# A change to a kernel

A Trainium2 kernel in Tile. Each change is traced through the code before it is run; then its result is given, and at the end why.

## The inputs

From the reference program:

~~~python
D_MODEL = 2048
BATCH = 1
SEQ = 256
DEPTH = 1
EPS = 1e-6
SSM_D_INNER = 2 * D_MODEL
SSM_HEAD_DIM = 64
SSM_N_HEADS = SSM_D_INNER // SSM_HEAD_DIM
SSM_N_GROUPS = 8
SSM_HEADS_PER_GROUP = SSM_N_HEADS // SSM_N_GROUPS
SSM_D_STATE = 128
SSM_CONV = 4
SSM_CHUNK = 128
SSM_CONV_DIM = SSM_D_INNER + 2 * SSM_N_GROUPS * SSM_D_STATE
SSM_PROJ = SSM_D_INNER + SSM_CONV_DIM + SSM_N_HEADS
GDN_N_HEADS = 16
GDN_HEAD_K = 128
GDN_HEAD_V = 256
GDN_KEY_DIM = GDN_N_HEADS * GDN_HEAD_K
GDN_VAL_DIM = GDN_N_HEADS * GDN_HEAD_V
GDN_CONV = 4
GDN_CHUNK = 64
GDN_CONV_DIM = 2 * GDN_KEY_DIM + GDN_VAL_DIM
GDN_PROJ = GDN_CONV_DIM + GDN_VAL_DIM + 2 * GDN_N_HEADS
N_BRANCHES = 2
GATE_PROJ = N_BRANCHES * D_MODEL
IN_PROJ = SSM_PROJ + GDN_PROJ + GATE_PROJ
PEER_HEADS = 8
PEER_N_KEYS = 128
PEER_N_EXPERTS = PEER_N_KEYS * PEER_N_KEYS
PEER_D_KEY = 256
PEER_HALF = PEER_D_KEY // 2
PEER_TOPK = 16
PEER_TOKEN_BLOCK = 128
kernel_name = "hybrid_ssd_gdn_peer_block"
~~~

The reference program's inputs, by name, type and shape:

~~~text
x: float32 [1, 256, 2048]
mix_norm_w: float32 [1, 2048]
w_in: float32 [1, 2048, 26720]
gate_b: float32 [1, 2, 2048]
ssm_conv_w: float32 [1, 4, 6144]
ssm_conv_b: float32 [1, 6144]
ssm_dt_bias: float32 [1, 64]
ssm_a_log: float32 [1, 64]
ssm_d: float32 [1, 64]
ssm_norm_w: float32 [1, 4096]
gdn_conv_w: float32 [1, 4, 8192]
gdn_dt_bias: float32 [1, 16]
gdn_a_log: float32 [1, 16]
gdn_norm_w: float32 [1, 256]
w_branch_ssm: float32 [1, 4096, 2048]
w_branch_gdn: float32 [1, 4096, 2048]
w_out: float32 [1, 2048, 2048]
ffn_norm_w: float32 [1, 2048]
peer_w_q: float32 [1, 2048, 2048]
peer_sub_keys: float32 [1, 8, 2, 128, 128]
peer_u: float32 [1, 16384, 2048]
peer_v: float32 [1, 16384, 2048]
final_norm_w: float32 [2048]
~~~

## The kernel

This version passes the check below. Parts that the changes do not touch are left out, as marked.

~~~python
from contextlib import ExitStack
import numpy as np
import concourse.bass as bass
import concourse.tile as tile
from concourse import mybir
F = mybir.dt.float32
FR = mybir.dt.float32r
F16 = mybir.dt.float16
U32 = mybir.dt.uint32
AF = mybir.ActivationFunctionType
OP = mybir.AluOpType
PSUM = bass.MemoryType.PSUM
DRAM = bass.MemoryType.DRAM
D = 2048
T = 256
EPS = 1e-6
NH = 16
NG = 8
GSCALE = 32768.0
SSM_BASE = 0
GDN_BASE = 10304
GATE_BASE = 22624
# ... lines 23 to 28 left out
    def bc(g):
        return [(b + 128 * g, 128), (c + 128 * g, 128)]
# ... lines 31 to 64 left out
class Stream:
    def __init__(self, tc, nc, ctx, units, raw_bufs, cut_bufs):
        self.nc, self.units = nc, units
        self.pr = ctx.enter_context(tc.tile_pool(name="wraw", bufs=raw_bufs))
        self.pc = ctx.enter_context(tc.tile_pool(name="wcut", bufs=cut_bufs))
        self.raw_bufs, self.ahead = raw_bufs, cut_bufs - 1
        self.raw, self.cut = {}, {}
        self.nl = self.ns = self.nu = 0
    def load(self, upto=10 ** 9):
        while self.nl < min(len(self.units), upto, self.ns + self.raw_bufs):
            ap, n = self.units[self.nl]
            t = self.pr.tile([128, 1024], F, name="raw")
            self.nc.sync.dma_start(t[:, :n], ap)
            self.raw[self.nl] = (t, n)
            self.nl += 1
    def split(self):
        t, n = self.raw.pop(self.ns)
        hi = self.pc.tile([128, 1024], FR, name="whi")
        lo = self.pc.tile([128, 1024], FR, name="wlo")
        step = n if self.ns else n // 2
        for c in range(0, n, step):
            s = slice(c, c + step)
            self.nc.scalar.activation(hi[:, s], t[:, s], AF.Copy)
            self.nc.vector.tensor_tensor(lo[:, s], t[:, s], hi[:, s].bitcast(F), op=OP.subtract)
        self.cut[self.ns] = (hi, lo)
        self.ns += 1
        self.load()
    def next(self):
        u = self.nu
        self.nu += 1
        while self.ns < len(self.units) and self.ns <= u + self.ahead:
            self.split()
        return self.cut.pop(u)
class Clock:
    FIXED = {"PE": 0.0, "DVE": 0.16, "Activation": 0.2, "Pool": 0.55, "SP": 0.0}
    EACH = {"PE": 0.00168, "DVE": 0.00105, "Activation": 0.00083, "Pool": 0.0019, "SP": 0.0}
    def __init__(self, nc):
        self.t = {e: 0.0 for e in self.FIXED}
        self.ready, self.last, self.now = {}, 0.0, 0.0
        nc.push_inst_callback(self.record)
    def record(self, inst):
        e = str(inst.engine).split(".")[-1]
        e = {"ACT": "Activation", "POOL": "Pool"}.get(e, e)
        if e not in self.t or not inst.outs:
            return
        out, ins = inst.outs[0], [i for i in inst.ins if hasattr(i, "bass_ap")]
        if not hasattr(out, "bass_ap"):
            return
        n = 1
        for _, c in list(out.ap)[1:]:
            n *= c
        start = max([self.t[e], self.t["PE"]] + [self.through(i) for i in ins])
        if "DMA" in type(inst).__name__:
            if e == "SP":
                return
            self.t[e] = start + 0.1
            end = start + 4.5
        elif e == "PE":
            fast = "float32r" in str(ins[0].dtype) or "float16" in str(ins[0].dtype)
            end = start + (n * 0.000417 + 0.0133 if fast else n * (0.00085 if inst.is_transpose else self.EACH[e]))
            self.t[e] = end
        else:
            end = start + self.FIXED[e] + n * self.EACH[e]
            self.t[e] = end
        end += 0.2
        name, span = self.place(out)
        self.ready.setdefault(name, {})[span] = end
        self.last = max(self.last, end)
    def place(self, a):
        ap = list(a.ap)
        lo = a.bass_ap.offset % ap[0][0] if ap[0][0] else 0
        return a.bass_ap.tensor.name, (lo, lo + 1 + sum((c - 1) * s for s, c in ap[1:]))
    def through(self, a):
        name, (lo, hi) = self.place(a)
        return max([t for (l, h), t in self.ready.get(name, {}).items() if l < hi and lo < h], default=0.0)
    def behind(self):
        return max(self.t["DVE"], self.t["Activation"]) - self.t["PE"]
    def all_through(self):
        return max(self.t["DVE"], self.t["Activation"]) + 0.2
class Background:
    def __init__(self, clock, backlog=2.5):
        self.q, self.clock, self.backlog = [], clock, backlog
    def add(self, gen):
        e = [gen, self.clock.all_through(), False, None]
        self.q.append(e)
        return e
    def _run(self, e):
        self.clock.last = 0.0
        try:
            w = next(e[0])
            e[3] = w if callable(w) else None
            e[1] = 0.0 if w == 0 else self.clock.last
        except StopIteration:
            e[2] = True
            self.q.remove(e)
    def _may(self, e):
        if e[3] is not None:
            if not e[3]():
                return False
            e[3] = None
            e[1] = self.clock.all_through()
        return e[1] <= self.clock.t["PE"]
    def step(self):
        for _ in range(2):
            if self.clock.behind() > self.backlog:
                return
            for e in self.q:
                if self._may(e):
                    self._run(e)
                    break
            else:
                return
    def force(self):
        for e in self.q:
            if e[3] is None or e[3]():
                e[3] = None
                self._run(e)
                break
    def drain(self, es):
        while not all(e[2] for e in es):
            may = [e for e in self.q if e[3] is None or e[3]()]
            e = min(may, key=lambda e: (max(e[1], self.clock.t["PE"]), e not in es))
            e[3] = None
            self._run(e)
def bc_ap(ap, n, parts=128):
    return bass.AP(tensor=ap.tensor, offset=ap.offset, ap=[[0, parts], [1, n]])
def block(ctx, tc, nc, I, out, dbg=None):
    cp = ctx.enter_context(tc.tile_pool(name="consts", bufs=1))
    T16 = ctx.enter_context(tc.tile_pool(name="act", bufs=4))
    big = ctx.enter_context(tc.tile_pool(name="big", bufs=4, space=PSUM))
    psp = ctx.enter_context(tc.tile_pool(name="psp", bufs=4, space=PSUM))
    dram = ctx.enter_context(tc.tile_pool(name="dram", bufs=1, space=DRAM))
    V, S, G, PE = nc.vector, nc.scalar, nc.gpsimd, nc.tensor
    order = schedule()
    tiles = in_proj_tiles()
    wide = {}
    units = []
    def add_units(name, off, count, n):
        src = I[name]
        for u in range(count):
            units.append((bass.AP(tensor=src.tensor, offset=src.offset + off + u * 128 * n,
                                  ap=[[n, 128], [1, n]]), n))
    off = 0
    for o in order:
        if o[0] == "in":
# ... lines 210 to 212 left out
            off += D * w
        else:
            add_units("w_" + o[1], o[2] * 512 * D, 8, 1024)
    add_units("w_out", 0, 32, 1024)
# ... lines 217 to 221 left out
    def big_tile():
        return big.tile([128, 512], F, name="acc")
    def ps_tile():
        return psp.tile([128, 512], F, name="pst")
    half = cp.tile([128, 2], F, name="half")
    V.memset(half[:, 0:1], -0.5)
    V.memset(half[:, 1:2], 0.5)
    warm = cp.tile([128, 1], F, name="warm")
    S.activation(warm, half[:, 0:1], AF.Exp)
    cst = cp.tile([128, 5 * 128], F, name="cst")
    ident, triu, bigm, ones, iota = (cst[:, 128 * i:128 * (i + 1)] for i in range(5))
    norms = cp.tile([128, 32], F, name="norms")
    S.dma_start(norms, I["norms"])
    w1, w2 = norms[:, 0:16], norms[:, 16:32]
    cols = cp.tile([128, 530], F, name="cols")
# ... lines 237 to 239 left out
    rows = cp.tile([128, 240], F, name="rows")
    xs = T16.tile([128, 2, D], F, name="t16")
    strm = Stream(tc, nc, ctx, units, 4, 3)
    first = ExitStack()
    xt = first.enter_context(tc.tile_pool(name="first", bufs=1)).tile([128, 16, T], F, name="xt")
    for n, (k0, k1) in enumerate(((0, 2), (2, 4), (4, 8), (8, 12), (12, 16))):
        nc.sync.dma_start(xt[:, k0:k1, :], I["xt"][:, k0:k1, :])
        strm.load(n + 1)
    bg = Background(Clock(nc))
    def halve():
        V.tensor_scalar(cols[:, 0:496], cols[:, 0:496], 0.5, None, op0=OP.mult)
    def power(dst, src, which, n):
        G.tensor_tensor(dst, src, half[:, which:which + 1].to_broadcast([128, n]), op=OP.pow)
    def tr(dst, src):
        PE.transpose(dst, src, ident)
    def row_scale(r, m, parts):
        V.tensor_reduce(m, parts, axis=mybir.AxisListType.X, op=OP.add)
        V.tensor_scalar(m, m, 1.0 / D, EPS, op0=OP.mult, op1=OP.add)
        power(r, m, 0, 2)
    xh = T16.tile([128, 16, T], FR, name="t16")
    xl = T16.tile([128, 16, T], FR, name="t16")
    sqp = cp.tile([128, 2, 4], F, name="sqp")
    junk = cp.tile([128, 512], F, name="junk")
    def split_t(hi, lo, src, scale):
        S.activation(hi, src, AF.Identity, scale=scale)
        V.scalar_tensor_tensor(lo, src, scale, hi.bitcast(F), op0=OP.mult, op1=OP.subtract)
    def x_part(k2):
        for k in (2 * k2, 2 * k2 + 1):
            split_t(xh[:, k, :], xl[:, k, :], xt[:, k, :], w1[:, k:k + 1])
    r1h = cp.tile([128, 2], F, name="r1h")
    q4 = cp.tile([128, 2], F, name="q4")
    r1 = cp.tile([128, 2], F, name="r1")
    def x_hook(k):
        if k == 0:
            x_part(2)
        if k % 2 and k // 2 + 3 < 8:
            x_part(k // 2 + 3)
        if k % 2 and k < 8:
            c = slice(k // 2 * 512, k // 2 * 512 + 512)
            nc.sync.dma_start(xs[:, :, c], I["x"][:, c].rearrange("(a p) c -> p a c", p=128))
# ... lines 280 to 284 left out
        if k == 15:
            nc.sync.dma_start(rows, bc_ap(I["rows"], 240))
            halve()
            m1 = cp.tile([128, 2], F, name="m1")
# ... lines 289 to 291 left out
    def x_square(n, tb):
        S.activation(junk, xs[:, tb, n * 512:(n + 1) * 512], AF.Square, accum_out=sqp[:, tb, n:n + 1])
# ... lines 294 to 296 left out
    accg = T16.tile([128, 2, D], F, name="t16")
    def product(lhs, nk, w, kpu, hook=None):
        ps = [big_tile() for _ in range(2)]
        for u in range(nk // kpu):
            hi, lo = strm.next()
            for a in range(kpu):
                k = u * kpu + a
                h_, l_ = hi[:, a * w:(a + 1) * w], lo[:, a * w:(a + 1) * w]
                for tb in range(2):
                    xa, xb = lhs(k, tb)
                    o = ps[tb][:, :w]
                    PE.matmul(o, xa, h_, start=k == 0, stop=False)
                    PE.matmul(o, xa, l_, start=False, stop=False)
                    PE.matmul(o, xb, h_, start=False, stop=k == nk - 1)
                if hook:
                    hook(k)
                bg.step()
        return ps
    def x_lhs(k, tb):
        return xh[:, k, tb * 128:(tb + 1) * 128], xl[:, k, tb * 128:(tb + 1) * 128]
    raw0 = cp.tile([128, 2, 352], F, name="raw0")
    dt = cp.tile([128, 2, 80], F, name="dt")
    acs = cp.tile([128, 2, 80], F, name="acs")
    ecs = cp.tile([128, 80], F, name="ecs")
    nec = cp.tile([128, 16], F, name="nec")
    toe = cp.tile([128, 80], F, name="toe")
    beta = cp.tile([128, 2, 16], F, name="beta")
    racs = dram.tile([80, 2, 128], F, name="racs")
    def small_gen():
        sm = raw0[:, :, 256:352]
        tmp = aux[:, 2].rearrange("p a b -> p (a b)")
        x_, e_, s_, s2, p_ = (tmp[:, 160 * i:160 * (i + 1)].rearrange("p (a b) -> p a b", a=2) for i in range(5))
        V.tensor_tensor(x_[:, :, :64], sm[:, :, :64], rows[:, None, 0:64].to_broadcast([128, 2, 64]), op=OP.add)
        V.tensor_tensor(x_[:, :, 64:], sm[:, :, 80:], rows[:, None, 64:80].to_broadcast([128, 2, 16]), op=OP.add)
        V.scalar_tensor_tensor(e_, x_, -1.0, x_, op0=OP.mult, op1=OP.max)
        S.activation(e_, e_, AF.Exp, scale=-1.0)
        S.activation(beta, sm[:, :, 64:80], AF.Tanh, scale=0.5)
        al = cp.tile([128, 80], F, name="al")
        S.activation(al, rows[:, 80:160], AF.Exp)
        V.tensor_scalar(beta, beta, 0.5, 0.5, op0=OP.mult, op1=OP.add)
        V.tensor_scalar(s_, e_, 2.0, None, op0=OP.add)
        V.reciprocal(s_, s_)
        V.tensor_tensor(s_, s_, e_, op=OP.mult)
        V.tensor_tensor(s2, s_, s_, op=OP.mult)
# ... lines 341 to 347 left out
        V.tensor_tensor(p_, p_, s_, op=OP.mult)
        V.scalar_tensor_tensor(dt, x_, 0.0, p_, op0=OP.max, op1=OP.add)
        V.scalar_tensor_tensor(x_, dt, -1.0, al[:, None, :].to_broadcast([128, 2, 80]), op0=OP.mult, op1=OP.mult)
        yield
        p = ps_tile()
        for tb in range(2):
            PE.matmul(p[:, tb * 80:(tb + 1) * 80], triu, x_[:, tb, :], start=True, stop=True)
        PE.matmul(p[:, 160:240], ones, x_[:, 0, :], start=True, stop=True)
        V.tensor_copy(acs, p[:, :160].rearrange("p (a b) -> p a b", a=2))
        V.tensor_tensor(toe, p[:, 160:240], acs[:, 0, :], op=OP.subtract)
        S.activation(ecs, acs[:, 1, :], AF.Exp)
        S.activation(toe, toe, AF.Exp)
# ... lines 360 to 362 left out
        for tb in range(2):
            tr(p[:80, tb * 128:(tb + 1) * 128], acs[:, tb, :])
        S.activation(aux[:80, 2, 0, :T], p[:80, :T], AF.Copy)
        S.dma_start(racs.rearrange("h a b -> h (a b)"), aux[:80, 2, 0, :T])
    mix = ExitStack()
    def conv(items, w, bias):
        for dst, src, c in items:
            S.activation(dst, src, AF.Identity, scale=w[:, c, 3:4], bias=0.0 if bias is None else bias[:, c:c + 1])
        for k in (2, 1, 0):
            s = 3 - k
            for dst, src, c in items:
                V.scalar_tensor_tensor(dst[:, s:], src[:, :T - s], w[:, c, k:k + 1], dst[:, s:], op0=OP.mult, op1=OP.add)
    def conv_silu(pool, src, nch, chunk_of, w, bias, dst):
        y = pool.tile([128, 4, T], F, name="t4", bufs=NT4[0])
# ... lines 377 to 384 left out
        th = pool.tile([128, 4, T], F, name="t4", bufs=NT4[0])
        for i0 in range(0, nch, 2):
            S.activation(th[:, i0:i0 + 2, :], y[:, i0:i0 + 2, :], AF.Tanh)
            V.scalar_tensor_tensor(dst[:, i0:i0 + 2, :], th[:, i0:i0 + 2, :], 1.0, y[:, i0:i0 + 2, :],
                                   op0=OP.add, op1=OP.mult)
    NT4 = [4]
    unread = []
    def input_tile():
        while len(unread) > 1:
            bg.force()
        unread.append(None)
        return mx.tile([128, 2, 512], F, name="t4", bufs=NT4[0])
    corners = [[dram.tile([2, 8, 2064], F, name=n + str(i)) for n in ("am", "ym")] for i in range(2)]
    def whole(m):
        return m.rearrange("c b e -> c (b e)")[:, :128 * 128].rearrange("c (p t) -> p c t", t=128)
    def diagonal(m, i):
        return m[i, :, :2048].rearrange("b (r t) -> b r t", t=128)[:, :, 0:16]
    def clear_corners():
        G.memset(accg[:, 0, :258], 0.0)
        for _, ym in corners:
            G.dma_start(ym.rearrange("a b e -> (a b e)").rearrange("(p e) -> p e", p=128), accg[:, 0, :258])
    def corner_inverses(am, ym):
        u, y, tm = (mx.tile([16, 16, 16], F, name=n, bufs=1) for n in ("cu", "cy", "ct"))
        for i in range(2):
            S.dma_start(u[8 * i:8 * i + 8], diagonal(am, i))
        G.memset(y, 0.0)
        G.memset(y.rearrange("p a b -> p (a b)")[:, 0:256:17], 1.0)
        yield
        for k in range(15, 0, -1):
            n = 16 - k
            V.tensor_tensor(tm[:, :k, :n], u[:, :k, k:k + 1].to_broadcast([16, k, n]),
                            y[:, k:k + 1, k:].to_broadcast([16, k, n]), op=OP.mult)
            V.tensor_tensor(y[:, :k, k:], y[:, :k, k:], tm[:, :k, :n], op=OP.subtract)
            if k in (13, 11, 9, 7, 4):
                yield 0
        yield
        for i in range(2):
            S.dma_start(diagonal(ym, i), y[8 * i:8 * i + 8])
        yield
    def gdn_gen(h, pt, zg, yref):
        if h > 2:
            yield lambda: h - 3 in past
        cT = mx.tile([128, 4, T], F, name="cT", bufs=3)
        yield from conv_silu(mx, lambda tb, i: pt[:, tb, i * 128:(i + 1) * 128], 4,
                             lambda i: (h, 16 + h, 32 + 2 * h, 33 + 2 * h)[i], gcw, None, cT)
        yield
        yield lambda: small_e[2] and live["dT"] < 2
        live["dT"] += 1
        dT = mx.tile([128, 2, 128], F, name="dT")
        S.dma_start(dT, racs[64 + h:65 + h].to_broadcast([128, 2, 128]))
        yield
        pv = ps_tile().rearrange("p (a b) -> p a b", a=2)
        for tb in range(2):
            for c in range(2):
                tr(pv[:, tb, c * 128:(c + 1) * 128], cT[:, 2 + c, tb * 128:(tb + 1) * 128])
        pk = ps_tile().rearrange("p (a b) -> p a b", a=4)
        w4 = mx.tile([128, 4], F, name="w4", bufs=3)
# ... lines 442 to 445 left out
        V.tensor_scalar(w4, w4, EPS, None, op0=OP.add)
        nk = mx.tile([128, 2], F, name="nk", bufs=3)
        power(nk, w4[:, 2:4], 1, 2)
        for tb in range(2):
            V.scalar_tensor_tensor(dT[:, tb, :], dT[:, tb, :], acs[:, tb, 64 + h:65 + h],
                                   bigm, op0=OP.subtract, op1=OP.add)
        S.activation(dT, dT, AF.Exp)
        kt = mx.tile([128, 128], F, name="kt", bufs=3)
        S.activation(kt, pk[:, 2, :], AF.Copy)
        cc = mx.tile([128, 4], F, name="cc", bufs=3)
        V.reciprocal(cc[:, 0:2], w4[:, 2:4])
# ... lines 457 to 461 left out
        for c in range(2):
            s = slice(c * 128, (c + 1) * 128)
            PE.matmul(pa[:, c, :, :], cT[:, 1, s], cT[:, 0:2, s], start=True, stop=True)
        vp = mx.tile([128, 2, 256], F, name="vp", bufs=3)
        for tb in range(2):
            S.activation(vp[:, tb, :], pv[:, tb, :], AF.Identity, scale=nk[:, tb:tb + 1])
        at = mx.tile([128, 2, 2, 128], F, name="at", bufs=3)
        V.tensor_tensor(at, pa, dT[:, :, None, :].to_broadcast([128, 2, 2, 128]), op=OP.mult)
        for c in range(2):
            V.tensor_scalar(at[:, c, 1, :], at[:, c, 1, :], cc[:, c:c + 1], None, op0=OP.mult)
        def level(l):
            b = mx.tile([128, 2, 128], F, name="lev", bufs=3)
            G.tensor_tensor(b, at[:, :, 1, :], masks[:, l - 4:l - 3, :].to_broadcast([128, 2, 128]), op=OP.mult)
            return b
        yield
        live["dT"] -= 1
        am, ym = corners[h % 2]
        S.dma_start(whole(am), at[:, :, 1, :])
        yield
        yield from corner_inverses(am, ym)
        b = level(4)
        xx = mx.tile([128, 2, 2, 128], F, name="xx", bufs=3)
        S.dma_start(xx[:, :, 1, :], whole(ym))
        yield
        for l in range(4, 7):
            pm = ps_tile().rearrange("p (a c b) -> p a c b", c=2, a=2)
            for c in range(2):
                tr(pm[:, 0, c, :], xx[:, c, 1, :])
            S.activation(xx[:, :, 0, :], pm[:, 0], AF.Copy)
            yield
            pm = ps_tile()[:, :256].rearrange("p (c a) -> p c a", c=2)
            for c in range(2):
                PE.matmul(pm[:, c, :], b[:, c, :], xx[:, c, 0, :], start=True, stop=True)
            m = mx.tile([128, 2, 128], F, name="mm", bufs=3)
            S.activation(m, pm, AF.Copy)
            if l < 6:
                b = level(l + 1)
            yield
            pb = ps_tile()[:, :256].rearrange("p (c b) -> p c b", c=2)
            for c in range(2):
                PE.matmul(pb[:, c, :], m[:, c, :], xx[:, c, 1, :], start=True, stop=True)
            V.tensor_tensor(xx[:, :, 1, :], xx[:, :, 1, :], pb, op=OP.subtract)
            yield
        yield lambda: live["u"] < 2
        live["u"] += 1
        pu = ps_tile()
        PE.matmul(pu[:, :256], xx[:, 0, 1, :], vp[:, 0, :], start=True, stop=True)
        u0 = mx.tile([128, 256], F, name="u0")
        S.activation(u0, pu[:, :256], AF.Identity, scale=cc[:, 0:1])
        ud = mx.tile([128, 256], F, name="ud")
        V.tensor_scalar(ud, pu[:, :256], cc[:, 2:3], None, op0=OP.mult)
        yield
        if h > 3:
            yield lambda: h - 4 in over
        o = mx.tile([128, 2, 256], F, name="o", bufs=4)
        so = mx.tile([128, 4], F, name="so", bufs=3)
        p = ps_tile().rearrange("p (a b) -> p a b", a=2)
        PE.matmul(p[:, 0, :], kt, ud, start=True, stop=True)
        PE.matmul(p[:, 1, :], at[:, 0, 0, :], u0, start=True, stop=True)
        st = mx.tile([128, 256], F, name="st")
        S.activation(st, p[:, 0, :], AF.Copy)
        V.tensor_copy(o[:, 0, :], p[:, 1, :])
        S.activation(junk[:, :256], p[:, 1, :], AF.Square, accum_out=so[:, 0:1])
        yield
        p = ps_tile().rearrange("p (a b) -> p a b", a=2)
        PE.matmul(p[:, 0, :], cT[:, 1, 128:], st, start=True, stop=True)
        PE.matmul(p[:, 1, :], cT[:, 0, 128:], st, start=True, stop=True)
        V.scalar_tensor_tensor(vp[:, 1, :], p[:, 0, :], nec[:, h:h + 1], vp[:, 1, :], op0=OP.mult, op1=OP.add)
        S.activation(o[:, 1, :], p[:, 1, :], AF.Identity, scale=ecs[:, 64 + h:65 + h])
        yield
        pu = ps_tile()
        PE.matmul(pu[:, :256], xx[:, 1, 1, :], vp[:, 1, :], start=True, stop=True)
        u1 = mx.tile([128, 256], F, name="u0")
        S.activation(u1, pu[:, :256], AF.Identity, scale=cc[:, 1:2])
        yield
        p = ps_tile()
        PE.matmul(p[:, :256], at[:, 1, 0, :], u1, start=True, stop=True)
        V.tensor_tensor(o[:, 1, :], o[:, 1, :], p[:, :256], op=OP.add)
        S.activation(junk[:, :256], o[:, 1, :], AF.Square, accum_out=so[:, 1:2])
# ... lines 541 to 544 left out
        past.add(h)
        live["u"] -= 1
        if not zg:
            yield lambda: zg
        for tb in range(2):
            S.activation(o[:, tb, :], o[:, tb, :], AF.Copy, scale=so[:, 2 + tb:3 + tb])
        G.tensor_tensor(o, o, zg[0][:, :, (h % 2) * 256:(h % 2) * 256 + 256], op=OP.mult)
        yield
        if h > 1 and ("gdn", h // 2 - 1) not in merged:
            yield lambda: ("gdn", h // 2 - 1) in merged
        if h < 2 and not yref:
            mx.tile([128, 32], F, name="pad", bufs=1)
        if not yref:
            yref += [mx.tile([128, 4, T], FR, name=n, bufs=1) for n in ("yh", "yl")]
# ... lines 559 to 567 left out
    def bc_gen(src, groups):
        dst = mx.tile([128, 4, T], F, name="bcT")
        for i, g in enumerate(groups):
            bcT[g] = dst[:, 2 * i:2 * i + 2, :]
        yield from conv_silu(mx, src, 2 * len(groups),
                             lambda i: 32 + 8 * (i % 2) + groups[i // 2], scw, scb, dst)
    def ssm_gen(g, pt, bce, zg, yref):
        xT = mx.tile([128, 4, T], F, name="xT")
        yield from conv_silu(mx, lambda tb, i: pt[:, tb, i * 128:(i + 1) * 128], 4, lambda i: 4 * g + i,
                             scw, scb, xT)
        scs = []
        for c in range(2):
            sc = mx.tile([128, 8, 128], F, name="sc", bufs=2)
            S.dma_start(sc, racs[None, 8 * g:8 * g + 8, c, :].to_broadcast([128, 8, 128]))
            scs.append(sc)
        yield
        if not bce[2]:
            yield lambda: bce[2]
        yield
        bT, cT = bcT[g][:, 0, :], bcT[g][:, 1, :]
        pc = ps_tile()
        tr(pc[:, 0:128], bT[:, 0:128])
        for c in range(2):
            s = slice(c * 128, (c + 1) * 128)
            PE.matmul(pc[:, 128 + c * 128:256 + c * 128], bT[:, s], cT[:, s], start=True, stop=True)
        bt = mx.tile([128, 128], F, name="bt")
        S.activation(bt, pc[:, 0:128], AF.Copy)
        cb = mx.tile([128, 2, 128], F, name="cb")
        V.tensor_tensor(cb, pc[:, 128:384].rearrange("p (a b) -> p a b", a=2),
                        triu[:, None, :].to_broadcast([128, 2, 128]), op=OP.mult)
        yield
        xdt = mx.tile([128, 2, 8, 64], F, name="xdt", bufs=1)
        y = mx.tile([128, 2, 512], F, name="ys", bufs=1)
        for tb in range(2):
# ... lines 602 to 604 left out
            p3 = p.rearrange("p (h d) -> p h d", h=8)
            V.tensor_tensor(xdt[:, tb], p3, dt[:, tb, 8 * g:8 * g + 8, None].to_broadcast([128, 8, 64]), op=OP.mult)
            V.tensor_tensor(y[:, tb, :].rearrange("p (h d) -> p h d", h=8), p3,
                            rows[:, 176 + 8 * g:184 + 8 * g, None].to_broadcast([128, 8, 64]), op=OP.mult)
            yield
        xe = mx.tile([128, 8, 64], F, name="xe", bufs=1)
        G.tensor_tensor(xe, xdt[:, 0], toe[:, 8 * g:8 * g + 8, None].to_broadcast([128, 8, 64]), op=OP.mult)
        for c in range(2):
            sc = scs[c]
            for hh in range(2):
                for i in range(4):
                    hd = 8 * g + 4 * hh + i
                    V.tensor_scalar(sc[:, 4 * hh + i, :], sc[:, 4 * hh + i, :], acs[:, c, hd:hd + 1], 0.0,
                                    op0=OP.subtract, op1=OP.min)
                q = sc[:, 4 * hh:4 * hh + 4, :]
                S.activation(q, q, AF.Exp)
                V.tensor_tensor(q, q, cb[:, c:c + 1, :].to_broadcast([128, 4, 128]), op=OP.mult)
                yield
            p = ps_tile()
            for i in range(8):
                PE.matmul(p[:, i * 64:(i + 1) * 64], sc[:, i, :], xdt[:, c, i, :], start=True, stop=True)
            p2 = ps_tile()
            V.tensor_tensor(y[:, c, :], y[:, c, :], p, op=OP.add)
            if c == 0:
                PE.matmul(p2, bt, xe, start=True, stop=True)
                st = mx.tile([128, 512], F, name="sst", bufs=1)
                S.activation(st, p2, AF.Copy)
            else:
                PE.matmul(p2, cT[:, 128:], st, start=True, stop=True)
                yo = mx.tile([128, 8, 64], F, name="yo", bufs=1)
                V.tensor_tensor(yo, p2.rearrange("p (h d) -> p h d", h=8),
                                ecs[:, 8 * g:8 * g + 8, None].to_broadcast([128, 8, 64]), op=OP.mult)
                V.tensor_tensor(y[:, 1, :], y[:, 1, :], yo.rearrange("p h d -> p (h d)"), op=OP.add)
            yield
        if not zg:
            yield lambda: zg
        so = mx.tile([128, 4], F, name="sso")
        for tb in range(2):
# ... lines 643 to 651 left out
        yield
        if g and ("ssm", g - 1) not in merged:
            yield lambda: ("ssm", g - 1) in merged
        if g == 0:
            mx.tile([128, 112], F, name="pad", bufs=1)
        yref += [mx.tile([128, 4, T], FR, name=n, bufs=1) for n in ("yh", "yl")]
# ... lines 658 to 660 left out
            for a in range(2):
                c = 2 * c2 + a
                for tb in range(2):
                    tr(p[:, a, tb * 128:(tb + 1) * 128], y[:, tb, c * 128:(c + 1) * 128])
            for a in range(2):
                c = 2 * c2 + a
                split_t(yh[:, c, :], yl[:, c, :], p[:, a, :], snw[:, 4 * g + c:4 * g + c + 1])
            yield
    def z_gate(ps, lst, zg):
        for tb in range(2):
            S.activation(zg[:, tb, :], ps[tb], AF.Tanh, scale=r1h[:, tb:tb + 1])
            V.scalar_tensor_tensor(zg[:, tb, :], zg[:, tb, :], 1.0, ps[tb], op0=OP.add, op1=OP.mult)
        lst.append(zg)
    def evac(ps, w, dst):
        for tb in range(2):
            S.activation(dst[:, tb, :w], ps[tb][:, :w], AF.Identity, scale=r1[:, tb:tb + 1])
    small_e = [None, 0, False]
    over, past = set(), set()
    live = {"dT": 0, "u": 0}
    gens, ys, bcT, bcE, gts = {}, {}, {}, {}, {}
    zgs = {("gdn", j): [] for j in range(NH // 2)}
    def gate_tile(ps, i, n):
        if not closed["gdn"]:
            gt = aux[:, (2, 3, 0)[n]]
        elif not closed["ssm"]:
            gt = mx.tile([128, 2, 512], F, name="gt")
        else:
            gt = pp.tile([128, 2, 512], F, name="p4", bufs=6)
        if not closed["ssm"]:
            gb = mx.tile([128, 512], F, name="gb", bufs=1)
        else:
            gb = pp.tile([128, 512], F, name="p4", bufs=6)
        G.dma_start(gb, bass.AP(tensor=I["gate_b"].tensor, offset=I["gate_b"].offset + i * D + n * 512,
                                ap=[[0, 128], [1, 512]]))
        for tb in range(2):
            V.scalar_tensor_tensor(gt[:, tb, :], ps[tb], r1[:, tb:tb + 1], gb, op0=OP.mult, op1=OP.add)
        S.activation(gt, gt, AF.Tanh, scale=0.5)
        gts[i, n] = gt
    def apply_gate(i, n):
        a = accg if i else accs[0]
        s = slice(n * 512, (n + 1) * 512)
        V.scalar_tensor_tensor(a[:, :, s], gts.pop((i, n)), 1.0, a[:, :, s], op0=OP.add, op1=OP.mult)
        gone.add((i, n))
        if (1 - i, n) in gone:
            mixed_cols.append(n)
            (G if n < 2 else V).tensor_tensor(accs[0][:, :, s], accs[0][:, :, s], accg[:, :, s], op=OP.add)
    gone = set()
    mixed_cols, mts = [], []
    def mt_gen(n):
        if n == 3:
            yield
        for k2 in (2 * n, 2 * n + 1):
            p = ps_tile().rearrange("p (a b) -> p a b", a=2)
            for a in range(2):
                for tb in range(2):
                    tr(p[:, a, tb * 128:(tb + 1) * 128], accs[0][:, tb, (2 * k2 + a) * 128:(2 * k2 + a + 1) * 128])
            split_t(mh[:, 2 * k2:2 * k2 + 2, :], ml[:, 2 * k2:2 * k2 + 2, :], p, 0.5)
            yield
    accs = []
    merged = set()
    closed = {"gdn": False, "ssm": False}
    def branch(kind, j):
        bg.drain([gens[kind, j, i] for i in range(2 if kind == "gdn" else 1)])
        yh, yl = ys[kind, j]
        if kind == "ssm" and j == 0:
            accs.append(T16.tile([128, 2, D], F, name="t16"))
        acc = accg if kind == "gdn" else accs[0]
        for n in range(4):
            ps = product(lambda k, tb: (yh[:, k, tb * 128:(tb + 1) * 128], yl[:, k, tb * 128:(tb + 1) * 128]),
                         4, 512, 2)
            for tb in range(2):
                d = acc[:, tb, n * 512:(n + 1) * 512]
                if j == 0:
                    S.activation(d, ps[tb], AF.Copy)
                else:
                    V.tensor_tensor(d, d, ps[tb], op=OP.add)
        merged.add((kind, j))
        if j == (NH // 2 if kind == "gdn" else NG) - 1:
            closed[kind] = True
            for key in list(gts):
                if closed[("ssm", "gdn")[key[0]]]:
                    apply_gate(*key)
    def late_z(k):
        if k == 1:
            z_gate(ps0, zgs["gdn", 0], aux[:, 0])
    mh = None
    for o in order:
        if o[0] == "br":
            branch(o[1], o[2])
            if o[1:] == ("ssm", NG - 1):
                mix.close()
                pp = ctx.enter_context(tc.tile_pool(name="peer", bufs=1))
                mh = pp.tile([128, 16, T], FR, name="m16", bufs=2)
                ml = pp.tile([128, 16, T], FR, name="m16", bufs=2)
            continue
        t = o[1]
        if t == ("sx", 0):
            mix.close()
            mix = ExitStack()
            mx = mix.enter_context(tc.tile_pool(name="ssm", bufs=2))
            NT4[0] = 5
            unread.append(None)
            bcE[0] = bg.add(bc_gen(lambda tb, i: raw0[:, tb, i * 128:(i + 1) * 128], [0]))
        ps = product(x_lhs, 16, wide[t], 2, {("gz", 0): x_hook, "small": late_z}.get(t))
        if t == ("gz", 0):
            first.close()
            aux = T16.tile([128, 4, 2, 512], F, name="t16")
            mx = mix.enter_context(tc.tile_pool(name="gdn", bufs=2))
            masks = mx.tile([128, 3, 128], F, name="masks", bufs=1)
            S.dma_start(masks, I["cst"][:, 1152:].rearrange("p (a b) -> p a b", a=3))
            clear_corners()
        if t == "small":
            evac(ps, 352, raw0)
            small_e = bg.add(small_gen())
        elif t[0] == "qkv":
            h = t[1]
            pt = input_tile()
            evac(ps, 512, pt)
            if h % 2 == 0:
                ys["gdn", h // 2] = []
            gens["gdn", h // 2, h % 2] = bg.add(gdn_gen(h, pt, zgs["gdn", h // 2], ys["gdn", h // 2]))
        elif t == ("gz", 0):
            ps0 = ps
        elif t[0] == "gz":
            z_gate(ps, zgs["gdn", t[1]], aux[:, (0, 1, 3)[t[1] % 3]])
        elif t[0] == "sx":
# ... lines 787 to 789 left out
            zgs["ssm", g], ys["ssm", g] = [], []
            gens["ssm", g, 0] = bg.add(ssm_gen(g, pt, bcE[g], zgs["ssm", g], ys["ssm", g]))
        elif t[0] == "bc":
            g = t[1]
            pt = input_tile()
            evac(ps, wide[t], pt)
            groups = [g, g + 1] if g < 7 else [7]
            e = bg.add(bc_gen(lambda tb, i, pt=pt: pt[:, tb, i * 128:(i + 1) * 128], groups))
            for gg in groups:
                bcE[gg] = e
        elif t[0] == "sz":
            z_gate(ps, zgs["ssm", t[1]], mx.tile([128, 2, 512], F, name="zg"))
        else:
            gate_tile(ps, t[1], t[2])
            if closed[("ssm", "gdn")[t[1]]]:
                apply_gate(t[1], t[2])
        while mh is not None and mixed_cols:
            mts.append(bg.add(mt_gen(mixed_cols.pop(0))))
    if dbg is not None and "mixed" in dbg:
        for tb in range(2):
            nc.sync.dma_start(dbg["mixed"][tb * 128:(tb + 1) * 128, :], accs[0][:, tb, :])
    h = T16.tile([128, 2, D], F, name="t16")
    hh = T16.tile([128, 16, T], FR, name="t16")
    hl = T16.tile([128, 16, T], FR, name="t16")
    sqh = cp.tile([128, 2, 4], F, name="sqh")
    def h_gen(n):
        for c2 in range(2):
            p = ps_tile().rearrange("p (a b) -> p a b", a=2)
            for a in range(2):
                k = 4 * n + 2 * c2 + a
                for tb in range(2):
                    tr(p[:, a, tb * 128:(tb + 1) * 128], h[:, tb, k * 128:(k + 1) * 128])
            for a in range(2):
                k = 4 * n + 2 * c2 + a
                split_t(hh[:, k, :], hl[:, k, :], p[:, a, :], w2[:, k:k + 1])
            yield
    keys = T16.tile([128, 16, 128], F, name="t16")
    G.dma_start(keys, I["keys"].rearrange("p (a b) -> p a b", a=16))
    for n in range(4):
        xr = pp.tile([128, 2, 512], F, name="p4", bufs=6)
        for tb in range(2):
            S.dma_start(xr[:, tb, :], I["x"][tb * 128:(tb + 1) * 128, n * 512:(n + 1) * 512])
        ps = product(lambda k, tb: (mh[:, k, tb * 128:(tb + 1) * 128], ml[:, k, tb * 128:(tb + 1) * 128]), 16, 512, 2,
                     (lambda k: bg.drain(mts) if k == 10 else None) if n == 0 else None)
        for tb in range(2):
            V.tensor_tensor(h[:, tb, n * 512:(n + 1) * 512], ps[tb], xr[:, tb, :], op=OP.add)
        e = bg.add(h_gen(n))
        for tb in range(2):
            S.activation(junk, h[:, tb, n * 512:(n + 1) * 512], AF.Square, accum_out=sqh[:, tb, n:n + 1])
    bg.drain([e])
    m2 = cp.tile([128, 2], F, name="m2")
    r2 = cp.tile([128, 2], F, name="r2")
    row_scale(r2, m2, sqh)
    if dbg is not None and "h" in dbg:
        for tb in range(2):
            nc.sync.dma_start(dbg["h"][tb * 128:(tb + 1) * 128, :], h[:, tb, :])
    def h_lhs(k, tb):
        return hh[:, k, tb * 128:(tb + 1) * 128], hl[:, k, tb * 128:(tb + 1) * 128]
    tv, i1f, i2f = (pp.tile([128, 2, 8, 16], F, name=n) for n in ("tv", "i1f", "i2f"))
    pos = pp.tile([128, 2, 8, 16], U32, name="pos")
    def top16(vals, idx, src, n):
        tmp = pp.tile([128, 256], F, name="tk_tmp", bufs=2)
        V.max(vals[:, 0:8], src)
        V.max_index(idx[:, 0:8], vals[:, 0:8], src)
        V.match_replace(tmp[:, :n], vals[:, 0:8], src, -3.0e38)
        V.max(vals[:, 8:16], tmp[:, :n])
        V.max_index(idx[:, 8:16], vals[:, 8:16], tmp[:, :n])
    def score_gen(i, q):
        qT = pp.tile([128, 4, T], F, name="p4", bufs=6)
        for c2 in range(2):
            p = ps_tile().rearrange("p (a b) -> p a b", a=2)
            for a in range(2):
                for tb in range(2):
                    tr(p[:, a, tb * 128:(tb + 1) * 128], q[:, tb, (2 * c2 + a) * 128:(2 * c2 + a + 1) * 128])
            S.activation(qT[:, 2 * c2:2 * c2 + 2, :], p, AF.Copy)
            yield
        sc = pp.tile([128, 2, 4, 128], F, name="p4", bufs=6)
        for tb in range(2):
            p = ps_tile().rearrange("p (a b) -> p a b", a=4)
            for a in range(4):
                PE.matmul(p[:, a, :], qT[:, a, tb * 128:(tb + 1) * 128], keys[:, 4 * i + a, :], start=True, stop=True)
            S.activation(sc[:, tb], p, AF.Copy)
            yield
        yield lambda: not i or es[i - 1][2]
        for tb in range(2):
            for hd in (2 * i, 2 * i + 1):
                sv = pp.tile([128, 2, 16], F, name="sv", bufs=2)
                si = pp.tile([128, 2, 16], U32, name="si", bufs=2)
# ... lines 878 to 882 left out
                cand = pp.tile([128, 16, 16], F, name="cand", bufs=1)
                V.tensor_tensor(cand, sv[:, 0, :, None].to_broadcast([128, 16, 16]),
                                sv[:, 1:2, :].to_broadcast([128, 16, 16]), op=OP.add)
                top16(tv[:, tb, hd, :], pos[:, tb, hd, :], cand.rearrange("p a b -> p (a b)"), 256)
                yield
    gdr = dram.tile([32, 128, 128, 8], F, name="gdr")
    hdr = dram.tile([32, 128, 4, T], F, name="hdr")
    iob = pp.tile([128, 128], F16, name="iob")
    V.tensor_copy(iob, iota)
    i1T = pp.tile([128, T], F16, name="i1T")
    i2T = pp.tile([128, T], F16, name="i2T")
    gp = pp.tile([128, 2, T], F16, name="gp")
    def gate_gen(score_es):
        yield lambda: all(e[2] for e in score_es)
        for tb in range(2):
            pi = pp.tile([128, 128], U32, name="pi", bufs=1)
            pf = pp.tile([128, 2, 128], F, name="pf", bufs=1)
            sel = pp.tile([128, 3, 128], F, name="sel", bufs=1)
# ... lines 901 to 906 left out
            for s, src in ((0, i1f), (1, i2f)):
                for h4 in range(0, 8, 4):
                    for hd in range(h4, h4 + 4):
                        e = pp.tile([128, 16, 16], F, name="cand", bufs=1)
                        V.tensor_tensor(e, pf[:, s, hd * 16:(hd + 1) * 16, None].to_broadcast([128, 16, 16]),
                                        iota[:, None, 0:16].to_broadcast([128, 16, 16]), op=OP.is_equal)
                        V.tensor_tensor(e, e, src[:, tb, hd:hd + 1, :].to_broadcast([128, 16, 16]), op=OP.mult)
                        V.tensor_reduce(sel[:, s, hd * 16:(hd + 1) * 16], e, axis=mybir.AxisListType.X, op=OP.add)
                        yield
            gt = sel[:, 2, :].rearrange("p (a b) -> p a b", a=8)
            V.tensor_tensor(gt, tv[:, tb], tv[:, tb, :, 0:1].to_broadcast([128, 8, 16]), op=OP.subtract)
            S.activation(gt, gt, AF.Exp)
            sm = pp.tile([128, 8], F, name="sm", bufs=1)
            V.tensor_reduce(sm, gt, axis=mybir.AxisListType.X, op=OP.add)
            V.reciprocal(sm, sm)
            V.tensor_tensor(gt, gt, sm[:, :, None].to_broadcast([128, 8, 16]), op=OP.mult)
            yield
            p = ps_tile().rearrange("p (a b) -> p a b", a=4)
# ... lines 925 to 929 left out
            gf = pp.tile([128, 128], F, name="gf", bufs=1)
            V.tensor_scalar(gf, p[:, 2, :], GSCALE, None, op0=OP.mult)
            V.tensor_copy(gp[:, 0, ts], gf)
            V.tensor_tensor(gp[:, 1, ts], gf, gp[:, 0, ts], op=OP.subtract)
            yield
        def build(n):
            ts = slice(4 * n, 4 * n + 4)
            oa = pp.tile([128, 4, 128], F16, name="oa", bufs=3)
            ob = pp.tile([128, 4, 128], F16, name="ob", bufs=1)
            b2 = pp.tile([128, 2, 4, 128], F16, name="b2", bufs=3)
            io = iob[:, None, :].to_broadcast([128, 4, 128])
            V.tensor_tensor(oa, io, i1T[:, ts, None].to_broadcast([128, 4, 128]), op=OP.is_equal)
            V.tensor_tensor(ob, io, i2T[:, ts, None].to_broadcast([128, 4, 128]), op=OP.is_equal)
            G.tensor_tensor(b2, ob[:, None, :, :].to_broadcast([128, 2, 4, 128]),
                            gp[:, :, ts, None].to_broadcast([128, 2, 4, 128]), op=OP.mult)
            return oa, b2
        stages = T16.tile([128, 4, 128, 8], F, name="t16")
# ... lines 947 to 964 left out
    for i in range(4):
        ps = product(h_lhs, 16, 512, 2)
        q = pp.tile([128, 2, 512], F, name="p4", bufs=6)
# ... lines 968 to 971 left out
    def act_gen(u, ps):
        a_ = pp.tile([128, 2, 512], F, name="p4", bufs=6)
        for tb in range(2):
            S.activation(a_[:, tb, :], ps[tb], AF.Gelu, scale=r2[:, tb:tb + 1])
        ht = pp.tile([128, 4, T], F, name="ht", bufs=1)
# ... lines 977 to 985 left out
    def gate_load(qg, half):
        ks = slice(16 * half, 16 * half + 16)
        src = gdr[ks, :, qg * 16:qg * 16 + 16, :].rearrange("k p i t -> p k i t")
        S.dma_start(gg[qg % 2][:, ks], src)
    def coef_load(qd):
        hq = pp.tile([128, 4, T], F, name="p4", bufs=6)
        S.dma_start(hq, hdr[qd])
        return hq
    def coef(qd, hq):
        g_ = gg[(qd // 4) % 2][:, :, (qd % 4) * 4:(qd % 4) * 4 + 4, :].rearrange("p k i t -> p i k t")
        h4 = hq.rearrange("p i (k t) -> p i k t", k=32)
        V.tensor_tensor(h4, h4, g_, op=OP.mult)
        hi, lo = cf[:, 0, qd % 2], cf[:, 1, qd % 2]
        S.activation(hi, hq, AF.Copy)
        V.tensor_tensor(lo, hq, hi.bitcast(F), op=OP.subtract)
    for u in range(32):
        if u == 31:
            bg.drain([ge])
            gg = [pp.tile([128, 32, 16, 8], F, name="m16", bufs=2) for _ in range(2)]
# ... lines 1005 to 1010 left out
        if u == 30:
            cf = T16.tile([128, 2, 2, 4, T], FR, name="t16")
    acc = [[big_tile() for _ in range(2)] for _ in range(2)]
    sqf = cp.tile([128, 2, 4], F, name="sqf")
    m3 = cp.tile([128, 2], F, name="m3")
    r3 = cp.tile([128, 2], F, name="r3")
# ... lines 1017 to 1029 left out
    def residual(hv, tb):
        for n in (2 * hv, 2 * hv + 1):
            d = h[:, tb, n * 512:(n + 1) * 512]
            V.tensor_tensor(d, acc[tb][n], d, op=OP.add)
            S.activation(junk, d, AF.Square, accum_out=sqf[:, tb, n:n + 1])
    def weigh(tb):
        G.tensor_tensor(h[:, tb, :1024], h[:, tb, :1024], fw[:, :1024], op=OP.mult)
    def final(tb):
        t1 = slice(tb, tb + 1)
        V.tensor_reduce(m3[:, t1], sqf[:, tb, :], axis=mybir.AxisListType.X, op=OP.add)
        V.tensor_scalar(m3[:, t1], m3[:, t1], 1.0 / D, EPS, op0=OP.mult, op1=OP.add)
        power(r3[:, t1], m3[:, t1], 0, 1)
        if tb == 0:
            weigh(1)
        d0, d1 = h[:, tb, :1024], h[:, tb, 1024:]
        S.activation(d0, d0, AF.Identity, scale=r3[:, t1])
        V.scalar_tensor_tensor(d1, d1, r3[:, t1], fw[:, 1024:], op0=OP.mult, op1=OP.mult)
        S.dma_start(out[tb * 128:(tb + 1) * 128, :1024], d0)
        nc.sync.dma_start(out[tb * 128:(tb + 1) * 128, 1024:], d1)
    held = []
    for i2, hv in v_order:
        qd = i2 // 4
        if hv == 0:
# ... lines 1053 to 1058 left out
            if i2 == 120:
                fw = T16.tile([128, D], F, name="t16")
# ... lines 1061 to 1083 left out
def lay_out(inputs):
    f = {k: np.asarray(v) for k, v in inputs.items()}
    A = {}
    tiles = in_proj_tiles()
# ... lines 1088 to 1095 left out
    def branch(w):
        return np.ascontiguousarray(w.reshape(8, 2, 2, 128, 4, 512).transpose(0, 4, 1, 3, 2, 5)).ravel()
    def square(w):
        return np.ascontiguousarray(w.reshape(8, 2, 128, -1, 512).transpose(3, 0, 2, 1, 4)).ravel()
# ... lines 1100 to 1110 left out
    def cols(a):
        return a.reshape(-1, 128).T
    def taps(a):
        return a.reshape(4, -1, 128).transpose(2, 1, 0).reshape(128, -1)
# ... lines 1115 to 1131 left out
def kernel(**inputs):
    import concourse.bacc as _bacc
    from concourse.bass_utils import run_bass_kernel_spmd as _run
    A = lay_out(inputs)
    nc = _bacc.Bacc("TRN2", target_bir_lowering=False, num_devices=1)
    I = {k: nc.dram_tensor(k, a.shape, mybir.dt.from_np(a.dtype), kind="ExternalInput").ap() for k, a in A.items()}
    out = nc.dram_tensor("out", (T, D), F, kind="ExternalOutput").ap()
    with tile.TileContext(nc) as tc, ExitStack() as ctx:
        ctx.enter_context(tc.manual_schedule())
        block(ctx, tc, nc, I, out)
    r = _run(nc, [A], core_ids=[0])
    return r.results[0]["out"].reshape(1, T, D)
~~~

## The check

Each version is built for the chip and then run in the instruction-level simulator with its race detector on. The run must end, and the outputs must be finite and agree with the reference within bounds. A version can fail by a data race, a semaphore race, a deadlock, NaN or inf, wrong values, a read of memory that it has not written, or a refusal by the build. The simulator fills memory that was never written with NaN and refuses most reads of bytes that still belong to an earlier tile. Tile gives a tile its slot at its first write; tiles of one tag take their slots in the order in which the code first writes them, while other ready work may be reordered; a deadlock over slots is found when the kernel is built. The race detector takes semaphore waits and drains, with what follows from them, as order. Queue order serves between TensorE's matmuls and transposes, except in the row-tile case below; on another engine it does not order a compute instruction's write after an earlier compute instruction's read, whatever the distance. It also counts as data races, when nothing orders them, two engines on one PSUM bank and 32-partition quadrant, reads included; two matmuls from different row tiles of one tiling mode into one bank and quadrant; and two Pool instructions in which different Q7 cores both read or both write the same 16 partitions, the cores being counted from each operand's start partition. A wait on an engine's compute instruction covers its earlier compute instructions. Most reads of SBUF or PSUM bytes last written under another tensor's name are refused, padding included.

## Change 1, to the kernel above

~~~diff
--- before.py
+++ after.py
@@ -96,7 +96,7 @@
             self.split()
         return self.cut.pop(u)
 class Clock:
-    FIXED = {"PE": 0.0, "DVE": 0.16, "Activation": 0.2, "Pool": 0.55, "SP": 0.0}
+    FIXED = {"PE": 0.0, "DVE": 0.16, "Activation": 0.2, "Pool": 0.65, "SP": 0.0}
     EACH = {"PE": 0.00168, "DVE": 0.00105, "Activation": 0.00083, "Pool": 0.0019, "SP": 0.0}
     def __init__(self, nc):
         self.t = {e: 0.0 for e in self.FIXED}
@@ -142,7 +142,7 @@
     def all_through(self):
         return max(self.t["DVE"], self.t["Activation"]) + 0.2
 class Background:
-    def __init__(self, clock, backlog=2.5):
+    def __init__(self, clock, backlog=3.0):
         self.q, self.clock, self.backlog = [], clock, backlog
     def add(self, gen):
         e = [gen, self.clock.all_through(), False, None]
@@ -161,8 +161,8 @@
         if e[3] is not None:
             if not e[3]():
                 return False
+            e[1] = 0.0 if e[3]() == "at once" else self.clock.all_through()
             e[3] = None
-            e[1] = self.clock.all_through()
         return e[1] <= self.clock.t["PE"]
     def step(self):
         for _ in range(2):
@@ -403,6 +403,8 @@
         G.memset(accg[:, 0, :258], 0.0)
         for _, ym in corners:
             G.dma_start(ym.rearrange("a b e -> (a b e)").rearrange("(p e) -> p e", p=128), accg[:, 0, :258])
+    def pool_free():
+        return "at once" if bg.clock.t["Pool"] < bg.clock.t["PE"] + 2.0 else False
     def corner_inverses(am, ym):
         u, y, tm = (mx.tile([16, 16, 16], F, name=n, bufs=1) for n in ("cu", "cy", "ct"))
         for i in range(2):
@@ -410,16 +412,16 @@
         G.memset(y, 0.0)
         G.memset(y.rearrange("p a b -> p (a b)")[:, 0:256:17], 1.0)
         yield
+        yield pool_free
         for k in range(15, 0, -1):
             n = 16 - k
-            V.tensor_tensor(tm[:, :k, :n], u[:, :k, k:k + 1].to_broadcast([16, k, n]),
+            G.tensor_tensor(tm[:, :k, :n], u[:, :k, k:k + 1].to_broadcast([16, k, n]),
                             y[:, k:k + 1, k:].to_broadcast([16, k, n]), op=OP.mult)
-            V.tensor_tensor(y[:, :k, k:], y[:, :k, k:], tm[:, :k, :n], op=OP.subtract)
-            if k in (13, 11, 9, 7, 4):
-                yield 0
-        yield
+            G.tensor_tensor(y[:, :k, k:], y[:, :k, k:], tm[:, :k, :n], op=OP.subtract)
+            if k % 3 == 1 and k > 1:
+                yield pool_free
         for i in range(2):
-            S.dma_start(diagonal(ym, i), y[8 * i:8 * i + 8])
+            G.dma_start(diagonal(ym, i), y[8 * i:8 * i + 8])
         yield
     def gdn_gen(h, pt, zg, yref):
         if h > 2:
@@ -478,7 +480,10 @@
         am, ym = corners[h % 2]
         S.dma_start(whole(am), at[:, :, 1, :])
         yield
+        yield lambda: not live["c"] and "at once"
+        live["c"] += 1
         yield from corner_inverses(am, ym)
+        live["c"] -= 1
         b = level(4)
         xx = mx.tile([128, 2, 2, 128], F, name="xx", bufs=3)
         S.dma_start(xx[:, :, 1, :], whole(ym))
@@ -490,16 +495,20 @@
             S.activation(xx[:, :, 0, :], pm[:, 0], AF.Copy)
             yield
             pm = ps_tile()[:, :256].rearrange("p (c a) -> p c a", c=2)
+            m = mx.tile([128, 2, 128], F, name="mm", bufs=3)
+            p0 = 64 if l == 6 else 0
             for c in range(2):
-                PE.matmul(pm[:, c, :], b[:, c, :], xx[:, c, 0, :], start=True, stop=True)
-            m = mx.tile([128, 2, 128], F, name="mm", bufs=3)
-            S.activation(m, pm, AF.Copy)
-            if l < 6:
+                if l < 6:
+                    PE.matmul(pm[:, c, :], b[:, c, :], xx[:, c, 0, :], start=True, stop=True)
+                else:
+                    PE.matmul(pm[64:, c, :], at[:64, c, 1, 64:], xx[:64, c, 0, :], start=True, stop=True)
+            S.activation(m[p0:], pm[p0:], AF.Copy)
+            if l < 5:
                 b = level(l + 1)
             yield
             pb = ps_tile()[:, :256].rearrange("p (c b) -> p c b", c=2)
             for c in range(2):
-                PE.matmul(pb[:, c, :], m[:, c, :], xx[:, c, 1, :], start=True, stop=True)
+                PE.matmul(pb[:, c, :], m[p0:, c, :], xx[p0:, c, 1, :], start=True, stop=True)
             V.tensor_tensor(xx[:, :, 1, :], xx[:, :, 1, :], pb, op=OP.subtract)
             yield
         yield lambda: live["u"] < 2
@@ -676,7 +685,7 @@
             S.activation(dst[:, tb, :w], ps[tb][:, :w], AF.Identity, scale=r1[:, tb:tb + 1])
     small_e = [None, 0, False]
     over, past = set(), set()
-    live = {"dT": 0, "u": 0}
+    live = {"dT": 0, "u": 0, "c": 0}
     gens, ys, bcT, bcE, gts = {}, {}, {}, {}, {}
     zgs = {("gdn", j): [] for j in range(NH // 2)}
     def gate_tile(ps, i, n):
~~~

### Trace

1. Hunks in order.
 - `Clock.FIXED`: Pool cost 0.55 to 0.65; trace-time model only.
 - `backlog` 2.5 to 3.0; trace-time only.
 - `_may`: a condition returning "at once" sets `e[1]` to 0.0.
 - New `pool_free`, reading the modelled Pool and PE clocks.
 - `corner_inverses`: products and subtractions on `tm`, `y` (tags cu, cy, ct, one slot each) move from VectorE to GpSimd; new yields; the two stores into `ym` move from the ScalarE queue to the GpSimd queue.
 - `gdn_gen`: lock `live["c"]` around `corner_inverses`.
 - Level loop: at l = 6 the masked 128-row product becomes a 64-row product into `pm[64:]`; `m` and `xx` are used from partition 64; `level(6)` is no longer built.
 - `live` gains "c".

2. Clock constants. They change which generator emits when, so emission order shifts. They write no device memory. Any slot order that depended on the old timing has to be protected by conditions; that is taken up in steps 4 and 5.

3. `_may`. For `pool_free` true, `e[3]()` is called twice with no emission between, so both calls agree. `e[1]` is 0.0, and `return e[1] <= self.clock.t["PE"]` is true, so `step` runs it at once. For old lambdas returning True or a nonempty list, comparison with "at once" is false and `all_through()` is used as before.

4. Can two generators both hold the corner tiles? First trip: head 0 sees `not live["c"]` true, resumes immediately and executes `live["c"] += 1`. Head 1 then gets False. In `drain` and `force` the condition is tested and the chosen generator is run with nothing between. The decrement follows the last yield of `corner_inverses`, after both stores are emitted. So one-slot `cu`, `cy`, `ct` are first written by the next head only after all the earlier head's accesses have been emitted. The slot wait points backwards; no cycle.

5. Do the other tags still suffice with more generators waiting?
 - `yield lambda: h - 3 in past` lets three heads be past their start. `at`, `xx`, `mm`, `lev` have three slots each.
 - A head holds one `b`: `level(4)`, then `level(5)` is made after the l = 4 matmuls on `b` are emitted. At l = 5 nothing is made. Three heads need at most three live `lev`.
 - `m` is now named before the matmul, but its slot comes at the ScalarE write, in the same place of the tag's order.
 - `dT` is returned before the lock, `live["u"]` is after it. A holder of `u` never waits on "c".
 These close.

6. Can trace-time waiting stall? `drain` takes `min(may, ...)`, which fails on an empty list, and `input_tile` loops on `force`, which may do nothing. `pool_free` is the first condition that depends on a clock.
 - After a stretch such as k = 15, 14, 13, six Pool operations cost 6 × 0.65 plus about 0.0019 × (2 × (15 + 28 + 39)), near 4.2 µs. Pool may then be over 2.0 ahead of PE and the holder is blocked until PE advances.
 - Inside `product`, PE advances with each k: six matmuls of 512 columns, about 0.227 each, near 1.4 µs. So `step` frees it after about two k.
 - Inside `drain` PE advances only by other generators. A pair whose last head still holds the lock while all others are blocked would empty `may`.
 - Load: a head needs 30 Pool operations, about 22 µs, roughly 2.6 µs for two levels, and its part of the gate multiplication. One `qkv` product is 96 × 0.227, about 22 µs, and half of a `gz` and half of a `branch` add about 22 more. Modelled Pool work, near 28 µs, is below about 43 µs of PE.
 So heads should pass the corner stage during products. Where the `br` entries stand is in `schedule`, left out. This remains a possibility, not a finding.

7. GpSimd legality and order. Operands are SBUF fp32: `u`, `y`, `tm`, 16 partitions. No PSUM operand. The Trainium skill says a Pool instruction reading what a different Q7 core wrote needs a wait. Here every operand starts at partition 0 of a 16-partition tile, so core 0 alone touches it, from both memsets to k = 1. k = 15: `tm[:, :15, :1]`, `y[:, :15, 15:]`, 15 elements; k = 8: 8 × 8; k = 1: 1 × 15. Shapes match their broadcasts. In-place subtraction uses identical input and output patterns. The write after read between `tm` reuse and `y` is a tracked dependency, as Tile creates semaphores for them. `u` arrives by two DMAs of 8 partitions, tracked into the first multiplication.

8. Stores. `G.dma_start(diagonal(ym, i), y[8 * i:8 * i + 8])`: source 8 partitions × 16 × 16; destination 8 × 16 rows of 16 contiguous words, 128 runs, no cast, dim 0 the partition on the SBUF side. DMAs are not ordered by queue according to the Trainium skill; the following `S.dma_start(xx[:, :, 1, :], whole(ym))` reads the same DRAM tile and gets completion waits on both. The next head's `memset(y)` waits for the store's read. Bytes off the diagonal blocks come from `clear_corners`. Closed.

9. The l = 6 algebra. `at[:, c, 1, :]` has key j on partitions and i on the free axis, made by `PE.matmul(pa[:, c, :, :], cT[:, 1, s], ...)`. The level joining two 64-blocks needs j in 0..63, i in 64..127. The mask values are in `lay_out`, left out; levels 16 to 32, 32 to 64, 64 to 128 fit `range(4, 7)`, and the same subtraction takes each. The old `pm` had nonzero rows 64..127 only, so `at[:64, c, 1, 64:]` transposed times `xx[:64, c, 0, :]` gives them: K = 64, M = 64, N = 128, out `pm[64:, c, :]`. Then `m[64:]` and `xx[64:, c, 1, :]`, K = 64, M = 128, N = 128, equals the old sum less zero terms.

10. Written memory. `xx[:, :, 0, :]` is written whole by the copy above; `pm[64:]` by both c; `m[64:]` alone is written and alone read. For l = 4, 5, `p0` is 0 and slices are whole. `at` stays live to the last output product. Closed.

11. Tile positions. The first matmul uses row tile 0, column tile 64, size 64 × 64; the second row tile 64, column 0. Starts of 0 and 64 agree with the operands. Are two row tiles ever unordered in one bank? Within `pm` both c use row 0; within `pb` both use row 64. `pm` and `pb` are separate tiles; a bank returns only after its reader, which waited on the matmul. TensorE and ScalarE on `pm` are ordered by that dependency. No conflict.

12. Weighing. No device-side fault was found. The riskiest new access is the 64-row product into `pm[64:]`, closed by `S.activation(m[p0:], pm[p0:], AF.Copy)` and the matching `m[p0:]`, `xx[p0:]` reads. What remains is an emptied `may` or a spinning `force` through `pool_free`, which depends on the schedule left out; the load count makes it unlikely. The forecast is a pass.

Verdict before the run: it passes the check (chance of passing: 71 in 100).

### Result

The version passed the check. It also gave the right result on a Trainium2 chip.

## Why change 1 passed

A near version deadlocked:

~~~text
DeadlockException: Deadlock detected!
Tile cy_1287 (needed by I-1291, InstMemset from kernel.py::412) is waiting for a slot of tag 'cy' (without tag= or offset=, a tile's tag is its name) of pool 'gdn' (bufs=1); all of that tag's slots are held by cy_1083.
Tile cu_1286 (needed by I-1289, InstDMACopy from kernel.py::411) is waiting for a slot of tag 'cu' (without tag= or offset=, a tile's tag is its name) of pool 'gdn' (bufs=1); all of that tag's slots are held by cu_1082.
[cut]
~~~

From that version to this one:

~~~diff
--- before.py
+++ after.py
@@ -143,5 +143,5 @@
         return max(self.t["DVE"], self.t["Activation"]) + 0.2
 class Background:
-    def __init__(self, clock, backlog=2.5):
+    def __init__(self, clock, backlog=3.0):
         self.q, self.clock, self.backlog = [], clock, backlog
     def add(self, gen):
@@ -481,5 +481,8 @@
         S.dma_start(whole(am), at[:, :, 1, :])
         yield
+        yield lambda: not live["c"] and "at once"
+        live["c"] += 1
         yield from corner_inverses(am, ym)
+        live["c"] -= 1
         b = level(4)
         xx = mx.tile([128, 2, 2, 128], F, name="xx", bufs=3)
@@ -683,5 +686,5 @@
     small_e = [None, 0, False]
     over, past = set(), set()
-    live = {"dT": 0, "u": 0}
+    live = {"dT": 0, "u": 0, "c": 0}
     gens, ys, bcT, bcE, gts = {}, {}, {}, {}, {}
     zgs = {("gdn", j): [] for j in range(NH // 2)}
~~~

The corner stage has one slot each for `cu`, `cy` and `ct` (`bufs=1`), yet it now gives up control at `yield pool_free` between its loop trips. While Pool is modelled 2.0 or more ahead of PE, that condition is False and another head may run.

In the near version nothing kept that head out. It reached `S.dma_start(u[8 * i:8 * i + 8], diagonal(am, i))` and `G.memset(y, 0.0)`. The message shows exactly these, I-1289 and I-1291, waiting for slots held by cu_1082 and cy_1083. Likely the earlier head's remaining operations came later in the emitted order, behind the blocked memset on Pool, so its slots could never be released.

Here `yield lambda: not live["c"] and "at once"` with `live["c"] += 1` admits one head. `live["c"] -= 1` comes only after both stores are emitted, so each slot wait points backwards.

The original kernel had the same single slots and no lock. Its `yield 0` made the earlier head, first in the queue, ready again at once. Its two bare yields before the stores likely relied on timing alone (not run separately).

The deciding rule, from the message and the code: a single slot passes on only after its holder's last access.

The trace in hindsight. The forecast was right. Step 4 decided it: the lock encloses every access to the single-slot tiles.

Step 6 is false at "roughly 2.6 µs for two levels": a level has 256 elements per partition, so 0.65 + 0.486 is 1.14, and two cost 2.27. Its total near 28 stands: 22.1 for the loop, 2.3 for levels, 1.6 for the gate, 1.8 for the two memsets, 0.65 for `power` and 0.2 for the stores give 28.6, before left-out lines.

The result settles step 6's doubt about an empty `may` or a spinning `force`, which rested on the left-out `schedule`. It also supports step 9's mask values, taken from the left-out `lay_out`.

To carry over. When a change adds yields inside a generator that holds `bufs=1` tiles, check that a condition, or the order in which the generators run, keeps every other generator that writes tiles of the same tags out from the first write until the last access has been emitted.
